# A change to a kernel

A Trainium2 kernel in raw Bass. Each change is traced through the code before it is run; then its result is given, and at the end why.

## The inputs

From the reference program:

~~~python
D_MODEL = 1024
BATCH = 1
SEQ = 256
DEPTH = 2
GRID_W = 64
CTX_LEN = 256
ROPE_BASE = 10000.0
EPS = 1e-6
N_MOD = 6
N_EVEN = (DEPTH + 1) // 2
N_ODD = DEPTH // 2
ATTN_BLK = 128
CONV_W = 4
CONV_PAD = (2, 1)
MLA_HEADS = 8
MLA_NOPE = 64
MLA_ROPE = 32
MLA_QK = MLA_NOPE + MLA_ROPE
MLA_V = 64
MLA_Q_RANK = 384
MLA_KV_RANK = 256
LRU_WIDTH = 512
LRU_BLOCKS = 8
LRU_BLOCK_DIM = LRU_WIDTH // LRU_BLOCKS
LRU_C = 8.0
AB_IN = MLA_Q_RANK + MLA_KV_RANK + MLA_ROPE + 2 * LRU_WIDTH
AB_OUT = MLA_HEADS * MLA_V + LRU_WIDTH
SWA_HEADS = 8
SWA_KV_HEADS = 2
SWA_HD = 64
WINDOW = 128
SSD_HEADS = 8
SSD_HD = 64
SSD_INNER = SSD_HEADS * SSD_HD
SSD_STATE = 128
SSD_GROUPS = 2
SSD_CHUNK = 128
SSD_CONV_DIM = SSD_INNER + 2 * SSD_GROUPS * SSD_STATE
CD_IN = SWA_HEADS * SWA_HD + 2 * SWA_KV_HEADS * SWA_HD + SSD_INNER + SSD_CONV_DIM + 2 * SSD_HEADS
CD_OUT = SWA_HEADS * SWA_HD + SSD_INNER
N_EXPERTS = 32
N_GROUPS = 4
EXPERTS_PER_GROUP = N_EXPERTS // N_GROUPS
TOP_K = 2
~~~

The reference program's inputs, by name, type and shape:

~~~text
x: float32 [1, 256, 1024]
c: float32 [1, 1024]
ctx: float32 [1, 256, 1024]
c_ctx: float32 [1024]
ada_w: float32 [2, 1024, 6144]
ada_b: float32 [2, 6144]
norm1_g: float32 [2, 1024]
norm2_g: float32 [2, 1024]
ab_w_in: float32 [1, 1024, 1696]
ab_w_out: float32 [1, 1024, 1024]
mla_q_norm_g: float32 [1, 384]
mla_w_q_up: float32 [1, 384, 768]
mla_kv_norm_g: float32 [1, 256]
mla_w_kv_up: float32 [1, 256, 1024]
mla_q_head_g: float32 [1, 96]
mla_k_head_g: float32 [1, 96]
lru_conv_w: float32 [1, 4, 512]
lru_conv_b: float32 [1, 512]
lru_w_a: float32 [1, 2, 8, 64, 64]
lru_b_a: float32 [1, 2, 512]
lru_w_x: float32 [1, 2, 8, 64, 64]
lru_b_x: float32 [1, 2, 512]
lru_lambda: float32 [1, 2, 512]
cd_w_in: float32 [1, 1024, 2320]
cd_w_out: float32 [1, 1024, 1024]
swa_q_head_g: float32 [1, 64]
swa_k_head_g: float32 [1, 64]
swa_sink: float32 [1, 8]
ssd_conv_w: float32 [1, 4, 1024]
ssd_conv_b: float32 [1, 1024]
ssd_a_log: float32 [1, 2, 8]
ssd_dt_bias: float32 [1, 2, 8]
ssd_d: float32 [1, 2, 8]
ssd_norm_g: float32 [1, 512]
router_w: float32 [1024, 32]
router_b: float32 [32]
moe_w_gate: float32 [2, 32, 1024, 512]
moe_w_up: float32 [2, 32, 1024, 512]
moe_w_down: float32 [2, 32, 512, 1024]
~~~

## The kernel

This version passes the check below. Parts that the changes do not touch are left out, as marked.

~~~python
import numpy as np
from contextlib import ExitStack
import concourse.bass as bass
from concourse import mybir
F32 = mybir.dt.float32
I32 = mybir.dt.int32
U32 = mybir.dt.uint32
ALU = mybir.AluOpType
ACT = mybir.ActivationFunctionType
AX = mybir.AxisListType
P = 128
D = 1024
KC = D // P
SEQ = 256
NT = 4
LT = SEQ // P
# ... lines 17 to 19 left out
BANK = 512
QR, KVR, RP = 384, 256, 32
NH, NOPE, QK, VD = 8, 64, 96, 64
# ... lines 23 to 27 left out
NE, NG, EPG, TOPK, DE = 32, 4, 8, 2, 512
MB = 32
MAXB = [(n * TOPK) // MB + NE for n in (2 * SEQ, SEQ)]
CB = P // MB
# ... lines 32 to 36 left out
        self.engine, self.sem, self.n = engine, sem, 0
    def step(self, ins):
        self.n += 1
        ins.then_inc(self.sem, 1)
        self.engine.wait_ge(self.sem, self.n)
# ... lines 42 to 46 left out
def cut(region, offset, *dims):
    n = int(np.prod(dims))
    flat = region[:, offset:offset + n]
    if len(dims) == 1:
        return flat
    names = "abcd"[:len(dims)]
    spec = f"p ({' '.join(names)}) -> p {' '.join(names)}"
    return flat.rearrange(spec, **{k: v for k, v in zip(names[1:], dims[1:])})
class Core:
    def __init__(self, nc, ctx, ins, outs):
# ... lines 57 to 63 left out
        self.ht_flat = sb("ht", NT * D)
        self.scr = sb("scratch", 15360)
        self.x = cut(self.x_flat, 0, NT, D)
        self.h = cut(self.h_flat, 0, NT, D)
        self.ht = cut(self.ht_flat, 0, KC, T)
        self.ident = sb("ident", P)
# ... lines 70 to 75 left out
        self.ps = [ctx.enter_context(nc.psum_tensor(f"bank{b}", [P, BANK], F32)) for b in range(8)]
        self.mod = nc.dram_tensor("mod", [2, 2 * NMOD * D], F32).ap()
        self.sorted_out = nc.dram_tensor("sorted_out", [(MAXB[0] + 1) * MB, D], F32).ap()
        self.act_chain = Chain(nc.scalar, self.sem("act_chain"))
        self.dve_chain = Chain(nc.vector, self.sem("dve_chain"))
        self.pool_chain = Chain(nc.gpsimd, self.sem("pool_chain"))
        self.stage_sems = []
    def sem(self, name):
        self.n_sem += 1
        handle = self.nc.alloc_semaphore(name=f"{name}_{self.n_sem}")
        self.stage_sems.append(handle)
        return handle
# ... lines 88 to 91 left out
    def bank(self, b, *dims):
        return cut(self.ps[b], 0, *dims)
    def hold_clock(self, out, n):
        width = out.shape[1] // P
        for _ in range(n):
            self.nc.tensor.matmul(out.rearrange("p (a f) -> p a f", f=P), self.ident[:],
                                  self.ident[:].unsqueeze(1).to_broadcast([P, width, P]), start=True, stop=True, skip_group_check=True)
class Modulation:
# ... lines 100 to 116 left out
        step, v = self.c.dve_chain.step, self.c.nc.vector
# ... lines 118 to 121 left out
    def load_weights(self, engine, a, done):
        layer, ch = self.chunks[a]
        w = self.c.i["ada_w"].rearrange("l (p k) m -> p l k m", k=KC)[:, layer]
        engine.dma_start(self.ring[a % len(self.ring)], w[:, :, ch * BANK:(ch + 1) * BANK]).then_inc(done, 16)
    def load_half_slot(self, engine, a, done):
        layer, ch = self.chunks[a]
        slot, half = ch // 2, a % 2
# ... lines 129 to 133 left out
        w, half = self.half_slot(a), a % 2
# ... lines 135 to 144 left out
    def load_tables(self, engine, done):
        i, Q = self.c.i, self.Q
        for q in range(Q):
# ... lines 148 to 152 left out
            for pair in range(len(self.scales) // 2):
                layer, ch = self.chunks[self.scales[2 * pair]]
                src = i[f"norm{ch // 6 + 1}_g"][layer].rearrange("(ch q n) -> q ch n", q=Q, n=P)[q]
                engine.dma_start(self.rows_of(self.gain, q, 2 * pair, 2 * pair + 2), src.partition_broadcast(2)).then_inc(done, 16)
    def product(self, a, bank, part=0):
# ... lines 158 to 163 left out
    def finish(self, a, bank, done, part=0):
        v = self.c.nc.vector
        row = self.bias[:, a * P:(a + 1) * P]
        last = v.tensor_tensor(row, self.c.ps[bank][:, part * P:part * P + P], row, ALU.add)
# ... lines 168 to 179 left out
def first_stage(c, md, first_chunk, other_chunks):
# ... lines 181 to 198 left out
    streams = [(c.ident[:], i["ident"]), (c.x[:, 0:LT, :], i["x"].rearrange("b (t p) d -> p (b t) d", p=P)),
# ... lines 200 to 204 left out
        c.sem(x) for x in ("ada_product", "ada_rows_copied", "ada_rows_turned", "shift_columns", "scale_columns"))
# ... lines 206 to 208 left out
    rows = cut(c.ring[0], 0, md.n, P)
    eps_set, means, roots, scaled, turned = (c.sem(x) for x in ("eps_set", "square_means", "roots_ready", "rows_scaled", "x_turned"))
# ... lines 211 to 221 left out
    with nc.Block() as block:
        @block.sync
        def _(sp):
            sp.dma_start(cond[:, 0, :], i["c"].rearrange("b (p k) -> p (b k)", k=KC)).then_inc(cond_in, 16)
            sp.dma_start(cond[:, 1, :], i["c_ctx"].rearrange("(p k) -> p k", k=KC)).then_inc(cond_in, 16)
            for a in range(md.n):
                md.load_half_slot(sp, a, w_in[a])
            sp.wait_ge(rows_t, 1)
            first_chunk(sp)
            other_chunks(sp)
        @block.scalar
        def _(act):
            for dst, src in streams + vectors:
                act.dma_start(dst, src).then_inc(loaded, 16)
            act.wait_ge(cond_in, 32)
            nc.scalar.activation(md.silu[:, :, :], cond[:, :, :], ACT.Silu).then_inc(cond_ready, 1)
            act.wait_ge(eps_set, 1)
            nc.scalar.activation(c.stat[:, NT + 1:NT + 2], eps, ACT.Sqrt)
            act.wait_ge(loaded, n_setup)
            for s in range(2):
                for t in range(s * LT, (s + 1) * LT):
                    nc.scalar.activation(c.h[:, t, :], c.x[:, t, :], ACT.Square, scale=D ** -0.5, accum_out=ss[:, t:t + 1]).then_inc(means, 1)
                act.wait_ge(means, (s + 1) * LT)
                of_stream = ss[:, s * LT:(s + 1) * LT]
                nc.scalar.activation(of_stream, of_stream, ACT.Sqrt, bias=eps).then_inc(roots, 1)
            act.wait_ge(shift_ready, 1)
            act.wait_ge(scale_ready, 2)
            for s in range(2):
                for b in (0, 2):
                    act.wait_ge(turned, turned_count(s, b))
                    for k in (2 * b, 2 * b + 1):
                        nc.scalar.activation(c.ht[:, k, s * W:(s + 1) * W], c.bank(4 * (1 - s) + b, 2, W)[:, k % 2, :], ACT.Identity,
                                             bias=modcol[:, s, 0, k:k + 1], scale=modcol[:, s, 1, k:k + 1])
        @block.tensor
        def _(pe):
# ... lines 257 to 260 left out
            def turn_rows(a):
                pe.wait_ge(rows_out, a + 1)
                nc.tensor.matmul(c.ps[2][:, a * P:(a + 1) * P], rows[:, a, :], c.ident[:], start=True, stop=True,
                                 skip_group_check=True).then_inc(rows_turned, 1)
# ... lines 265 to 330 left out
def mod_row(c, stream, layer, slot, n=1):
    at = (layer * NMOD + slot) * D
    return c.mod[stream, at:at + n * D].partition_broadcast(P)
# ... lines 334 to 338 left out
    nc, step = c.nc, c.dve_chain.step
# ... lines 340 to 342 left out
    nc, step = c.nc, c.dve_chain.step
# ... lines 344 to 356 left out
def conv_channels(c, dst, src, m, w_cols, b_col, width, streams=2):
    nc, step = c.nc, c.dve_chain.step
# ... lines 359 to 367 left out
    nc, step = c.nc, c.dve_chain.step
# ... lines 369 to 378 left out
    nc, step = c.nc, c.dve_chain.step
# ... lines 380 to 407 left out
        self.sp = [c.scr[:, 15272 + 8 * j:15280 + 8 * j] for j in range(3)]
# ... lines 409 to 422 left out
def project_lru_stage(c, m, w_in, md, ada_in):
    nc, i = c.nc, c.i
    S = c.sem
    cb = c.cols_ab
    NB = 4
# ... lines 428 to 441 left out
        S(x) for x in ("log_a_ready", "tanh_ready", "a_ready", "root_in_ready", "root_ready", "lru_gate_gelu"))
# ... lines 443 to 451 left out
    with nc.Block() as block:
        @block.sync
        def _(sp):
            for d in range(2):
                for g, name in enumerate(("lru_w_a", "lru_w_x")):
                    for half in range(2):
                        src = i[name][0, d].rearrange("(j two) r q -> two r j q", two=2)[half]
                        at = 64 * (half ^ g)
                        sp.dma_start(m.wg[64 * half:64 * half + 64, d, :, at:at + 64], src).then_inc(gates_in, 16)
            sp.wait_ge(product, 4)
            load_chunk(c, sp, i["ab_w_in"], w_in, CHUNKS_AB, 3)
            sp.wait_ge(cleared, 16 * len(parts))
            sp.dma_start(m.wq, i["mla_w_q_up"].rearrange("o (k p) n -> p (o k) n", p=P)).then_inc(up_in, 16)
            sp.dma_start(m.wkv, i["mla_w_kv_up"].rearrange("o (k p) n -> p (o k) n", p=P)).then_inc(up_in, 16)
            sp.wait_ge(product, 8)
            md.load_weights(sp, 0, ada_in[0])
            sp.wait_ge(scaled_in, 1)
            md.load_weights(sp, 1, ada_in[1])
        @block.gpsimd
        def _(pool):
            zero_pads(c, m.xrp, 4)
            pool.sem_inc(pads, 1)
            none, rows = c.scr[:, 10144:10144 + D], c.sorted_out.shape[0]
            nc.gpsimd.memset(none, 0.0).then_inc(zeros, 1)
            pool.wait_ge(zeros, 1)
            for r in parts:
                n = min(P, rows - r)
                pool.dma_start(c.sorted_out[r:r + n, :], none[0:n, :]).then_inc(cleared, 16)
            pool.wait_ge(cleared, 16 * len(parts))
        @block.tensor
        def _(pe):
# ... lines 483 to 498 left out
            def gates(n):
# ... lines 500 to 502 left out
                for g in range(2):
                    for half in range(2):
                        rows, to = slice(64 * half, 64 * half + 64), slice(64 * (half ^ g), 64 * (half ^ g) + 64)
# ... lines 506 to 520 left out
        def _(act):
# ... lines 522 to 528 left out
            for n in range(8):
# ... lines 530 to 537 left out
                if n % 2:
                    t = n // 2
                    act.wait_ge(out_v, t + 1)
                    rows = c.ps[(4 + t) % NB][:, 0:QR]
# ... lines 542 to 561 left out
            for t in range(NT):
                u = by_vector[-1] + 1 + t
                copy_out(u)
                latent, turned = (c.ps[u % NB][:, 0:KVR], c.ps[u % NB][:, KVR:KVR + RP])
# ... lines 566 to 635 left out
def mla_stage(c, m, md, ada_in, used, next_chunks):
    nc, i = c.nc, c.i
    S = c.sem
    lat_mean, lat_root, lat_norm, lat_turned, cq_t, ckv_t = (
        S(x) for x in ("latent_mean", "latent_root", "latent_normed", "latent_turned", "cq_turned_copied", "ckv_turned_copied"))
    up_squared, gains_set = S("up_squared"), S("gain_columns_set")
    up, up_out, mean_r, root_r, head_ready, head_turned, head_copied = (
        S(x) for x in ("up_product", "up_copied", "head_mean", "head_root", "head_ready", "head_turned", "head_t_copied"))
    query_turned = S("query_latent_turned")
    small_in, preset, tables_in, columns = S("mla_small_in"), S("mod_tables_preset"), S("mod_tables_in"), S("cond_columns")
# ... lines 646 to 649 left out
    rows = [w.rearrange("p (h f) -> p h f", h=NH) for w in m.work]
# ... lines 651 to 663 left out
        def _(sp):
            sp.dma_start(m.qg, row_bcast(i["mla_q_head_g"])).then_inc(small_in, 16)
            sp.dma_start(m.kg, row_bcast(i["mla_k_head_g"])).then_inc(small_in, 16)
            sp.dma_start(m.rope_flat, i["rope_ab"]).then_inc(small_in, 16)
            for j, name in enumerate(("mla_q_head_g", "mla_k_head_g")):
                col = i[name].rearrange("o (f one) -> (o f) one", one=1)
                sp.dma_start(m.gain_cols[0:NOPE, 2 * j:2 * j + 1], col[0:NOPE]).then_inc(small_in, 16)
                sp.dma_start(m.gain_cols[0:QK, 2 * j + 1:2 * j + 2], col).then_inc(small_in, 16)
            for a in range(2, md.n):
                if a >= R:
                    sp.wait_ge(ada_product, a - R + 1)
                md.load_weights(sp, a, ada_in[a % R])
            for load, freed in zip(next_chunks, (md.n - 3, md.n - 2, md.n)):
                sp.wait_ge(ada_product, freed)
                load(sp)
        @block.gpsimd
        def _(pool):
            for j in range(2):
                nc.gpsimd.memset(m.gain_cols[NOPE:QK, 2 * j:2 * j + 1], 1.0).then_inc(gains_set, 1)
                pool.wait_ge(gains_set, j + 1)
            md.preset_tables(preset)
            pool.wait_ge(preset, 2)
            md.load_tables(pool, tables_in)
            nc.clear_and_free_semaphores(used)
# ... lines 688 to 845 left out
def attention_stage(c, units, q_of, k_of, v_of, scale, dst_t, p, pt, sink=None, mask=None, sp_work=None, sp_end=None, md=None, out=None, store_rows=None, ada_in=None, freed=None, norm=None):
# ... lines 847 to 849 left out
    scored, masked, nmax_r, exp_r, p_ready, turned, pt_ready, product, out_r = (
        c.sem(x) for x in ("scored", "masked", "negative_max", "exp_done", "probs_ready", "probs_turned", "probs_t_copied", "pv_product", "attn_copied"))
# ... lines 852 to 868 left out
    with nc.Block() as block:
        @block.sync
        def _(sp):
            if store_rows:
                store_rows(sp)
            if out:
                out.load_gates(sp)
            load_tables(c, moe, sp)
            if md:
                R = len(md.ring)
                sp.wait_ge(ada_product, 1)
                md.load_weights(sp, R, ada_in[0])
            if sp_work:
                sp_work(sp)
            if freed:
                products, load = freed
                sp.wait_ge(out_product, products)
                load(sp)
            if md:
                for a in range(R + 1, md.n):
                    sp.wait_ge(ada_product, a - R + 1)
                    md.load_weights(sp, a, ada_in[a % R])
                sp.wait_ge(ada_done, md.n)
                md.store(sp, stored)
                if sp_end:
                    sp_end(sp)
                sp.wait_ge(stored, 16 * md.Q * len(md.segments))
        @block.gpsimd
        def _(pool):
            if md:
                md.preset_tables(preset)
                pool.wait_ge(preset, 2)
                md.load_tables(pool, tables_in)
# ... lines 902 to 959 left out
        def _(act):
# ... lines 961 to 972 left out
            for u in range(n):
                act.wait_ge(turned, u + 1)
# ... lines 975 to 977 left out
                nc.scalar.activation(pt[:, u % 4, k0:NT, :], c.bank(4 + u % 2, 4, P)[:, k0:NT, :], ACT.Copy).then_inc(pt_ready, 1)
# ... lines 979 to 989 left out
        def _(dve):
            step = c.dve_chain.step
            def maximum(u):
                h, t, k0 = units[u]
                dve.wait_ge(scored, u + 1)
# ... lines 995 to 1020 left out
            for u in range(n):
# ... lines 1022 to 1034 left out
                if u % 2:
# ... lines 1036 to 1040 left out
                    if j in out_after:
                        if out_before(j) == 0:
                            dve.wait_ge(out.gate_in, 16 * len(out.streams))
# ... lines 1044 to 1048 left out
RING = 3
YB = 4
class Output:
    def __init__(self, c, layer, tiles, after, left, wo, halves, gates_at, tmps_at, wo_in):
        self.c, self.layer, self.wo, self.halves, self.wo_in = c, layer, wo, halves, wo_in
        self.units = [(t, q) for t in tiles for q in range(2)]
        self.after, self.left = after, left
        self.gate_in = c.sem("out_gate_in")
        self.streams = sorted({t // LT for t in tiles})
        self.gates = [c.scr[:, gates_at + s * D:gates_at + (s + 1) * D] for s in self.streams]
        self.tmps = [c.scr[:, at:at + BANK] for at in tmps_at]
    def load_gates(self, engine):
        for s in self.streams:
            engine.dma_start(self.gates[s], mod_row(self.c, s, self.layer, 2)).then_inc(self.gate_in, 16)
# ... lines 1063 to 1068 left out
    def add(self, u, bank, tmp):
        (t, q), c, v = self.units[u], self.c, self.c.nc.vector
        cols = slice(q * BANK, (q + 1) * BANK)
        c.dve_chain.step(v.tensor_tensor(tmp, c.ps[bank][:], self.gates[t // LT][:, cols], ALU.mult))
        return v.tensor_tensor(c.x[:, t, cols], c.x[:, t, cols], tmp, ALU.add)
class MoE:
    def __init__(self, c, layer):
# ... lines 1076 to 1089 stand in the diff
        self.rw = cut(c.scr, 0, KC, NE)
        self.rb = c.scr[:, 256:288]
        self.count = c.scr[:, 288:320]
        self.before = cut(c.scr, 320, 2, P)
# ... lines 1094 to 1110 left out
        self.prior, self.spare = c.scr[:, 1960:1992], c.scr[:, 1992:2024]
        self.nb_col, self.key_col, self.prior_col, self.e_col, self.place_col, self.back_col = (c.scr[:, j:j + 1] for j in range(1950, 1956))
        self.modcol = cut(c.scr, 3024 if layer else 1868, 2, 2, KC)
        self.stack = c.scr[:, 1900:1932]
        self.steps = c.scr[:, 1932:1932 + nt * P // MB]
# ... lines 1116 to 1122 stand in the diff
            self.pick = cut(c.scr, 128, nt, MB)
            self.w_wide, self.match = (c.scr[:, at:at + TOPK * nt * P] for at in (1216, 1728))
            self.spread, self.gated, self.gate_rows = (c.scr[:, at:at + D // CB] for at in (2240, 2496, 2752))
            self.slot_col = c.scr[:, 3008:3009]
            self.cur, self.cur_first = (cut(c.scr, at, 2, nt) for at in (3012, 3016))
            self.sum_banks = [[c.ps[4 + 2 * t + half] for half in range(2)] for t in range(nt)]
# ... lines 1129 to 1133 left out
        self.xt = cut(c.scr, 576, KC, MB)
# ... lines 1135 to 1140 left out
        self.spare_down = {RING + a: (place, c.sem(f"spare_down_in{a}")) for a, place in enumerate(places[:1 + layer])}
        self.semaphores += [done for _, done in self.spare_down.values()]
        self.pair = cut(c.scr, 4096, NT, 2, D)
        self.gate = [c.ht[:, 0:4, s * LT * P:(s + 1) * LT * P] for s in range(2)]
def output_front_stage(c, m, tiles, ahead, out, sp_work):
    nc, nt = c.nc, m.nt
    S = c.sem
    product, taken = S("out_product"), S("out_added")
    means, roots, scaled, turned, ht_ready, ht_odd, h_ready = (
        S(x) for x in ("square_means", "roots_ready", "rows_scaled", "x_turned", "ht_ready", "ht_odd", "h_ready"))
    part_logits, part_copied, logits, scored, chosen, ranked, stacked = (
# ... lines 1152 to 1158 stand in the diff
        ahead_rows, ahead_col, places = c.ps[4][:, 0:NE], c.ps[5][0:NE, 0:1], c.bank(6, 3, NE)
    streams = range(nt // LT)
    last_stream = nt // LT - 1
    ss, rest = m.sum_sq, [t for t in tiles if t >= ahead]
    W = LT * P
    left_units = [out.units[u] for u, _ in out.left]
# ... lines 1165 to 1170 stand in the diff
            sp_work(sp)
            sp.wait_ge(product, left)
            load_matrix(c, m, sp, 1, 1, "moe_w_gate")
            if m.layer == 0:
# ... lines 1175 to 1198 stand in the diff
                if t >= first_tile:
                    act.wait_ge(taken, 2 * (t - first_tile) + 2)
# ... lines 1201 to 1203 left out
            def evict(s, banks):
                for b in banks:
                    act.wait_ge(turned, 4 * s + b + 1)
# ... lines 1207 to 1210 left out
            act.wait_ge(m.cols_in, 16 * len(streams))
# ... lines 1212 to 1217 left out
            for s in streams:
                act.wait_ge(part_logits, s + 1)
# ... lines 1220 to 1225 stand in the diff
                s = t // LT
                pe.wait_ge(scaled, t + 1)
                for b in range(4):
                    if s > 0 and t % LT == 0:
                        pe.wait_ge(ht_ready, 4 * (s - 1) + b + 1)
                    for k in (2 * b, 2 * b + 1):
                        last = nc.tensor.transpose(c.bank(4 + b, 2, LT, P)[:, k % 2, t % LT, :], c.h[:, t, k::KC], c.ident[:])
                    if t % LT == LT - 1:
                        last.then_inc(turned, 1)
            def part_product(s):
# ... lines 1236 to 1240 left out
                for i in range(KC // CB):
                    for q in range(CB):
                        k = q * (KC // CB) + i
# ... lines 1244 to 1249 stand in the diff
                    for ready in range(min(LT, first_tile)):
                        turn(ready)
# ... lines 1252 to 1255 left out
            pe.wait_ge(m.small_in, 64)
            for s in range(last_stream):
                part_product(s)
            c.hold_clock(c.ps[3][:], 1 if last_stream else 2)
            turn(last_tile)
            pe.wait_ge(taken, left)
            c.hold_clock(c.ps[3][:], 1)
            part_product(last_stream)
            pe.wait_ge(stacked, 1)
            for s in streams:
                pe.wait_ge(part_copied, s + 1)
# ... lines 1267 to 1284 stand in the diff
                last = nc.tensor.matmul(rank[:, t + 1:nt + 1, :], every, m.oh[:, t:t + 1, :].to_broadcast([P, nt - t, NE]),
                                        start=False, stop=t == nt - 1)
            last.then_inc(ranked, 1)
            if m.summed:
                pe.wait_ge(weights_ready, 1)
                for k in range(TOPK):
# ... lines 1291 to 1297 stand in the diff
            nc.tensor.matmul(ahead_col, m.ahead[0:NE, :], m.before[0:NE, 1, 0:1], start=True, stop=True).then_inc(load_ranks, 1)
            pe.wait_ge(h_ready, nt)
            pe.wait_ge(picked, 1)
            last = gather_rows(c, m, m.pick_0, range(early))
            if early == nt:
                last.then_inc(gathered, 1)
            pe.wait_ge(placed, 1)
            nc.tensor.matmul(places, m.before[0:NE, 1, :], m.sums[0:NE, :, :], start=True, stop=True).then_inc(sums_ready, 1)
            if early < nt:
                gather_rows(c, m, m.pick_0, range(early, nt)).then_inc(gathered, 1)
# ... lines 1308 to 1315 stand in the diff
        def _(dve):
# ... lines 1317 to 1324 left out
            v.tensor_reduce(m.stack, c.ident[:].rearrange("p (q e) -> p e q", e=MB), AX.X, ALU.add).then_inc(stacked, 1)
            dve.wait_ge(m.small_in, 64)
# ... lines 1327 to 1348 left out
            dve.wait_ge(out.gate_in, 16 * len(streams))
# ... lines 1350 to 1356 left out
            dve.wait_ge(m.cols_in, 16 * len(streams))
            for b in (1, 3):
                dve.wait_ge(turned, 4 * last_stream + b + 1)
# ... lines 1360 to 1363 left out
            dve.wait_ge(scored, 1)
# ... lines 1365 to 1420 left out
            if early == nt:
                dve.wait_ge(gathered, 1)
                turn_gathered(c, m).then_inc(first_turned, 1)
# ... lines 1424 to 1434 left out
def load_matrix(c, m, sp, e, j, name):
    at = slice(e, e + 1) if isinstance(e, int) else bass.ds(e, 1)
    if name == "moe_w_down":
        dst, src, done = m.down[j], c.i[name].rearrange("l e (p k) n -> l p e (k n)", k=DE // P), m.down_in[j]
    else:
        dst, src, done = m.gu[j][:, int(name == "moe_w_up")], c.i[name].rearrange("l e (p k) n -> l p e (k n)", k=KC), m.gu_in[j]
    sp.dma_start(dst.rearrange("p k n -> p (k n)"), src[m.layer][:, at, :].rearrange("p e n -> p (e n)")).then_inc(done, 16)
def load_half(c, m, sp, e, j, name, half, done):
    at = slice(e, e + 1) if isinstance(e, int) else bass.ds(e, 1)
    dst, k = (m.down[j], DE // P) if name == "moe_w_down" else (m.gu[j][:, int(name == "moe_w_up")], KC)
    n = dst.shape[2]
    src = c.i[name].rearrange("l e (p k) n -> l p e (k n)", k=k)[m.layer][:, at, half * k // 2 * n:(half + 1) * k // 2 * n]
    sp.dma_start(dst[:, half * k // 2:(half + 1) * k // 2, :].rearrange("p k n -> p (k n)"), src.rearrange("p e n -> p (e n)")).then_inc(done, 16)
# ... lines 1448 to 1453 left out
    for half in range(2):
# ... lines 1455 to 1460 left out
def load_gate_up(c, m, sp, e, j):
    load_matrix(c, m, sp, e, j, "moe_w_gate")
    load_matrix(c, m, sp, e, j, "moe_w_up")
# ... lines 1464 to 1472 stand in the diff
        sp.dma_start(m.modcol[:, s], c.mod[s, at:at + 2 * D].rearrange("(a p k) -> p a k", a=2, k=KC)).then_inc(m.cols_in, 16)
    load_router(c, m, sp)
    if m.summed:
        for q in range(CB):
            at = (m.layer * NMOD + 5) * D + q * (D // CB)
            sp.dma_start(m.gate_rows[MB * q:MB * q + MB, :], c.mod[0, at:at + D // CB].partition_broadcast(MB)).then_inc(m.gate_in, 16)
def load_router(c, m, sp):
    sp.dma_start(m.rw, c.i["router_w"].rearrange("(p k) e -> p k e", k=KC)).then_inc(m.small_in, 16)
    sp.dma_start(m.rb, c.i["router_b"].partition_broadcast(P)).then_inc(m.small_in, 16)
# ... lines 1482 to 1495 stand in the diff
                                c.bank(2, 16, NE)[:, 0:nt, :], ALU.mult, ALU.add))
    step(v.tensor_tensor(m.pairs, m.chosen, m.rank[:, 0:nt, :].unsqueeze(1).to_broadcast([P, TOPK, nt, NE]), ALU.mult))
    step(v.tensor_reduce(m.cur, m.pairs, AX.X, ALU.add))
    if m.summed:
# ... lines 1500 to 1502 left out
def experts_stage(c, m, used=()):
    nc, nt = c.nc, m.nt
    S = c.sem
    gathered, xt_ready, gu_first, gu_product, silu_r, hm_ready, hmt_ready, y_product, y_copied = (
        S(x) for x in ("rows_gathered", "rows_turned", "gate_up_first_half", "gate_up_product", "silu_ready", "hidden_ready", "hidden_turned",
                       "down_product", "block_out_copied"))
# ... lines 1509 to 1513 left out
    FQ, DQ = DE // CB, D // CB
# ... lines 1515 to 1520 left out
    with nc.Block() as block:
        @block.sync
        def _(sp):
            spare = range(RING, RING + len(m.spare_down))
# ... lines 1525 to 1561 left out
            for s in range(nt // LT):
                sp.dma_start(m.gate[s], mod_row(c, s, m.layer, 5).rearrange("p (k n) -> p k n", n=LT * P)).then_inc(m.gate_in, 16)
        if used:
            @block.gpsimd
            def _(pool):
                nc.clear_and_free_semaphores(list(used))
        @block.tensor
        def _(pe):
            def gather():
                gather_rows(c, m, m.pick, range(nt)).then_inc(gathered, 1)
# ... lines 1572 to 1578 stand in the diff
                    down_loads = rounds * 16
                place_0, place_last = (isinstance(e, int) and e == at for at in (0, NE - 1))
                first = 0 if place_0 else bound(pe, e, 0, last_block - 1)
                end = m.first_end if place_0 else bound(pe, e + 1, 1, last_block)
                gu_loads = rounds * 32 + 32 if j or isinstance(rounds, int) and rounds == 0 else rounds * 32 + 64
                gu_waits = [(w, 32) for w in m.last_gu_in] if place_last else [(m.gu_in[j], gu_loads), None]
                down_waits = [(w, 16) for w in m.last_down_in] if place_last else [(down_in, down_loads), None]
# ... lines 1586 to 1653 left out
        def _(dve):
# ... lines 1655 to 1661 left out
            def pick(n):
# ... lines 1663 to 1665 left out
                v.tensor_tensor(m.pick, m.hit[:, 0], m.hit[:, 1], ALU.add).then_inc(picked, 1)
# ... lines 1667 to 1683 left out
def experts_sum_stage(c, m, out):
    nc, nt = c.nc, m.nt
    S = c.sem
    gathered, xt_ready, gu_first, gu_product, silu_r, hm_ready, hmt_ready, y_product = (
        S(x) for x in ("rows_gathered", "rows_turned", "gate_up_first_half", "gate_up_product", "silu_ready", "hidden_ready", "hidden_turned", "down_product"))
# ... lines 1689 to 1694 left out
    FQ, DQ = DE // CB, D // CB
# ... lines 1696 to 1701 left out
    with nc.Block() as block:
        @block.sync
        def _(sp):
            spare = range(RING, RING + len(m.spare_down))
# ... lines 1706 to 1750 left out
        def _(pe):
            def gather():
                gather_rows(c, m, m.pick, range(nt)).then_inc(gathered, 1)
# ... lines 1754 to 1759 left out
            def add_block(n, stop, slots=False):
# ... lines 1761 to 1764 left out
                for turn in range(2):
                    if turn:
                        pe.wait_ge(half_added, n)
                    for q in range(CB):
                        t = (q + turn) % 2
                        last = nc.tensor.matmul(m.sum_banks[t][q // 2][:, q % 2 * DQ:(q % 2 + 1) * DQ], m.spread[MB * q:MB * q + MB, t * P:(t + 1) * P],
                                                m.gated[MB * q:MB * q + MB, :], start=False, stop=stop and turn == 1, skip_group_check=True)
                    last.then_inc(added if turn else half_added, 1)
# ... lines 1773 to 1779 stand in the diff
                    down_loads = rounds * 16
                place_0, place_last = (isinstance(e, int) and e == at for at in (0, NE - 1))
                first = 0 if place_0 else bound(pe, e, 0, last_block - 1)
                end = m.first_end if place_0 else bound(pe, e + 1, 1, last_block)
                gu_loads = rounds * 32 + 32 if j or isinstance(rounds, int) and rounds == 0 else rounds * 32 + 64
                gu_waits = [(w, 32) for w in m.last_gu_in] if place_last else [(m.gu_in[j], gu_loads), None]
                down_waits = [(w, 16) for w in m.last_down_in] if place_last else [(down_in, down_loads), None]
# ... lines 1787 to 1825 left out
        def _(act):
            act.wait_ge(slots_known, 1)
            nc.scalar.activation(m.w_wide, c.ps[3][:], ACT.Copy).then_inc(weights_wide, 1)
            n = total(act)
            with act.Fori(0, n) as b:
                act.wait_ge(gu_product, b + 1)
                nc.scalar.activation(m.sg, c.ps[1][:, 0:FQ], ACT.Silu).then_inc(silu_r, 1)
            act.wait_ge(added, n + 1)
            for t in range(nt):
                nc.scalar.activation(c.x[:, t, BANK:D], m.sum_banks[t][1][:], ACT.Copy).then_inc(copied[t], 1)
        @block.vector
        def _(dve):
# ... lines 1838 to 1845 left out
            def pick(n):
# ... lines 1847 to 1849 left out
                v.tensor_tensor(m.pick, m.hit[:, 0], m.hit[:, 1], ALU.add).then_inc(picked, 1)
# ... lines 1851 to 1869 left out
            dve.wait_ge(m.gate_in, 16 * CB)
            dve.sem_inc(gated, 1)
            n = total(dve)
            with dve.Fori(0, n) as b:
# ... lines 1874 to 1883 left out
                v.tensor_tensor(m.gated, c.ps[3][:, 0:DQ], m.gate_rows, ALU.mult).then_inc(gated, 1)
            dve.wait_ge(added, n + 1)
            for t in range(nt):
                v.tensor_copy(c.x[:, t, 0:BANK], m.sum_banks[t][0][:]).then_inc(copied[t], 1)
# ... lines 1888 to 1916 left out
        self.sp = [cut(c.scr, o + 128 + 64 * j, NT, 2 * SH) for j in range(3)]
# ... lines 1918 to 1940 left out
def combine_project_ssd_stage(c, mo, m, prefetch, w_in, load_wo, used):
    nc, i = c.nc, c.i
    S = c.sem
    QUERY, XBC, GATE = 4, 6, 14
    TILE_ORDER = (0, 1, QUERY, 2, 3, QUERY + 1)
    tiles, streams = range(NT), range(NT // LT)
# ... lines 1947 to 1950 left out
    cols_in, eps_set, means, roots, scaled, turned, act_evicted, dve_evicted = (
        S(x) for x in ("mod_columns_in", "eps_set", "square_means", "roots_ready", "rows_scaled", "x_turned", "ht_even", "ht_odd"))
# ... lines 1953 to 1958 left out
        S(x) for x in ("xs_turned", "xs_copied", "cumulated", "cb_product", "cb_masked", "row_broadcast", "exponent_ready", "decay_ready",
                       "mixer_ready", "pair_done", "y_done"))
    y_mean, y_root, y_sq, consts = S("y_mean"), S("y_root"), S("y_squares"), S("ones_set")
    kb_ready, to_end_ready, xdt_end, b_turned, b_copied, state_product, state_out, c_ready = (
        S(x) for x in ("kb_ready", "decay_to_end", "inputs_to_end", "b_turned", "b_copied", "state_product", "state_copied", "c_scaled"))
# ... lines 1964 to 1966 left out
        S(x) for x in ("head_mean", "head_root", "head_ready", "head_turned", "head_t_copied", "queries_copied"))
# ... lines 1968 to 2000 left out
        def _(sp):
            row = (mo.layer + 1) * NMOD * D
            for s in streams:
                sp.dma_start(modcol[:, s], c.mod[s, row:row + 2 * D].rearrange("(a p k) -> p a k", a=2, k=KC)).then_inc(cols_in, 16)
            for t in tiles:
                sp.wait_ge(gathered[t], 32)
            prefetch(sp)
            sp.dma_start(m.bias, i["ssd_dt_bias"].rearrange("o d h -> o (d h)")[0].partition_broadcast(P)).then_inc(steps_in, 16)
            sp.dma_start(m.alog, i["ssd_a_log"].rearrange("o d h -> o (d h)")[0].partition_broadcast(P)).then_inc(steps_in, 16)
            loads = [(m.tri, i["tri"].rearrange("p (a b) -> p a b", a=4)), (m.far, i["far"].rearrange("p (a b) -> p a b", a=2)),
                     (m.d2_flat, i["ssd_d"].rearrange("o d h -> o (d h)")[0].partition_broadcast(P)),
                     (m.qg, row_bcast(i["swa_q_head_g"])), (m.kg, row_bcast(i["swa_k_head_g"])), (m.rope_flat, i["rope_cd"]),
                     (m.sink, row_bcast(i["swa_sink"]))]
            sp.wait_ge(added, NT)
            for dst, src in loads:
                sp.dma_start(dst, src).then_inc(side, 16)
            sp.wait_ge(product, done(QUERY - 1))
            load_cd_chunk(c, sp, w_in, 3)
            sp.wait_ge(product, XBC)
            load_cd_chunk(c, sp, w_in, 4)
            sp.wait_ge(side, SMALL)
            sp.wait_ge(product, GATE + 4)
            load_wo(sp)
        @block.gpsimd
        def _(pool):
            for t in tiles:
                for k in range(TOPK):
                    pool.indirect_dma_start(mo.pair[:, t, k, :], None, c.sorted_out,
                                            bass.IndirectOffsetOnAxis(ap=c.slot[:, k * NT + t:k * NT + t + 1], axis=0)
                                            ).then_inc(gathered[t], 16)
            pool.wait_ge(added, LT)
            zero_pads(c, m.xbp, 8)
            pool.sem_inc(pads, 1)
            nc.gpsimd.memset(m.ones, 1.0).then_inc(consts, 1)
            nc.gpsimd.memset(m.eps, EPS).then_inc(consts, 1)
            nc.clear_and_free_semaphores(used)
            for n in range(NS):
                h, d = head_of(n)
                pool.wait_ge(e_exp, n + 1)
                nc.gpsimd.tensor_tensor(m.e[n % 6][:, LT, :], m.e[n % 6][:, LT, :], m.u[:, 6 + h // (SH // 2), 0:SEQ], ALU.mult).then_inc(c_ready, 1)
# ... lines 2041 to 2460 left out
def program(nc, ins, outs):
    with ExitStack() as ctx:
# ... lines 2463 to 2467 left out
        last = Modulation(c, [(1, 2, Modulation.CH)], [(c.ring[0], j * KC * BANK) for j in (0, 2, 1)],
                          c.ring[1][:, 8192:9984], c.ring[1][:, 9984:10240])
        everyone = range(NT)
        mo = MoE(c, 0)
# ... lines 2472 to 2481 left out
        used = c.done_semaphores([*mo.semaphores, *late_in])
# ... lines 2483 to 2487 left out
        after = {NH // 2 * (u // 2 + 1) + 2 + u % 2: (u, range(KC)) for u in range(2 * (NT - 1))}
        out = Output(c, 0, everyone, after, [(u, range(KC)) for u in range(2 * (NT - 1), 2 * NT)], m.wo, (m.attn_t, m.gr), 9120, (1344, 3072), wo_in)
        units = [(h, t, 0 if t < LT else LT) for t in everyone for h in range(NH)]
        attention_stage(c, units, lambda h, t: m.qt[0:QK, h, t * P:(t + 1) * P], lambda h: m.kt[0:QK, h, :],
# ... lines 2492 to 2498 stand in the diff
        experts_stage(c, mo, used)
# ... lines 2500 to 2503 left out
        done_moe, mo = mo, MoE(c, 1)
# ... lines 2505 to 2508 left out
        combine_project_ssd_stage(c, done_moe, m, first_chunks, w_in, load_wo, c.done_semaphores([*w_in, wo_in, *mo.semaphores]))
# ... lines 2510 to 2515 left out
        after = {0: (2, scan_half), 1: (3, scan_half), 2: (0, scan_half), 3: (1, scan_half), 5: (0, attn_half), 6: (1, attn_half)}
# ... lines 2517 to 2520 left out
        attention_stage(c, units, lambda h, t: m.qt[half_of(h), h // 2, t * P:(t + 1) * P], lambda h: m.kt[half_of(h), h // (NH // KVH), :],
                        lambda h, k: m.kv[:, k, KVH * HD + h // (NH // KVH) * HD:KVH * HD + (h // (NH // KVH) + 1) * HD],
                        HD ** -0.5, m.attn_t, m.p, m.pt, sink=m.sink, mask=lambda t: (1 - t, m.far[:, t, :]), sp_work=loads, out=out,
# ... lines 2524 to 2530 stand in the diff
INPUTS = ["x", "c", "ctx", "c_ctx", "ada_w", "ada_b", "norm1_g", "norm2_g", "ab_w_in", "ab_w_out", "mla_q_norm_g",
# ... lines 2532 to 2534 left out
          "router_w", "router_b", "moe_w_gate", "moe_w_up", "moe_w_down"]
# ... lines 2536 to 2566 left out
~~~

## The check

Each version is built for the chip and then run in the instruction-level simulator with its race detector on. The run must end, and the outputs must be finite and agree with the reference within bounds. A version can fail by a data race, a semaphore race, a deadlock, NaN or inf, wrong values, a read of memory that it has not written, or a refusal by the build. The simulator fills memory that was never written with NaN and refuses most reads of bytes that still belong to an earlier tile.

## Change 1, to the kernel above

~~~diff
--- before.py
+++ after.py
@@ -1076,14 +1076,13 @@
         self.layer = layer
         self.nt = nt = NT if layer == 0 else LT
         self.small_in = c.sem("router_in")
-        self.rows_in = c.sem("mod_rows_in")
         self.gate_in = c.sem("expert_gate_in")
         self.cols_in = c.sem("mod_columns_in")
         self.sum_sq, self.eps, self.loaded = c.stat[:, 40:44], c.stat[:, 44:45], c.stat[:, 45:46]
         self.gu_in = [c.sem(f"gate_up_in{j}") for j in range(RING)]
         self.down_in = [c.sem(f"down_in{j}") for j in range(RING)]
         self.last_gu_in, self.last_down_in = ([c.sem(f"last_{name}_{half}_in") for half in ("first", "second")] for name in ("gate_up", "down"))
-        self.semaphores = [self.small_in, self.rows_in, self.gate_in, self.cols_in, *self.gu_in, *self.down_in, *self.last_gu_in, *self.last_down_in]
+        self.semaphores = [self.small_in, self.gate_in, self.cols_in, *self.gu_in, *self.down_in, *self.last_gu_in, *self.last_down_in]
         slots = (c.ring[0], c.ring[1], c.scr[:, 3072:])
         self.gu = [cut(s, 0, 2, KC, DE) for s in slots]
         self.down = [cut(s, 2 * KC * DE, DE // P, D) for s in slots]
@@ -1116,7 +1115,6 @@
         self.part = c.scr[:, 2448:2448 + T]
         self.pairs = cut(c.scr, 2448, 2, nt, NE)
         self.over = cut(c.scr, 2448, NE, nt * P // MB)
-        self.rows = [cut(c.scr, 15360 - 2 * D * (nt // LT - s), 2, D) for s in range(nt // LT)]
         self.summed = layer == 1
         if self.summed:
             self.hit = cut(c.scr, 0, 2, nt, MB)
@@ -1152,7 +1150,7 @@
         S(x) for x in ("part_logits", "part_copied", "router_logits", "router_scores", "experts_chosen", "ranks", "ident_stacked"))
     compared, load_ranks, placed, sums_ready = (S(x) for x in ("loads_compared", "load_ranks", "experts_placed", "places_summed"))
     weights_ready, picked, gathered, bounds_out = (S(x) for x in ("row_weights_ready", "first_rows_picked", "first_rows_gathered", "bounds_written"))
-    early, first_turned = nt - nt // 4, S("first_rows_turned")
+    early, first_turned, rows_back = nt - nt // 4, S("first_rows_turned"), S("rows_turned_back")
     if m.summed:
         ahead_rows, ahead_col, places = c.ps[1][:, P:P + NE], c.ps[1][0:NE, P + 64:P + 65], c.bank(1, 3, NE)
     else:
@@ -1165,6 +1163,10 @@
     last_tile, first_tile, left = nt - 1, left_units[0][0], len(out.left)
     def spread(ap, n):
         return ap.unsqueeze(len(ap.shape)).to_broadcast([*ap.shape, n])
+    def back_banks(t):
+        if m.summed:
+            return ((6, 7), (2, 3))[t]
+        return (4, 5) if t % LT == 0 else (6, 7)
     with nc.Block() as block:
         @block.sync
         def _(sp):
@@ -1175,24 +1177,12 @@
                 load_matrix(c, m, sp, 1, 1, "moe_w_up")
                 sp.wait_ge(taken, left)
                 load_gate_up(c, m, sp, 2, 2)
-                sp.wait_ge(h_ready, LT)
             else:
                 sp.wait_ge(taken, left)
-            load_half(c, m, sp, 2, 2, "moe_w_down", 0, m.down_in[2])
+                load_matrix(c, m, sp, 2, 2, "moe_w_down")
             sp.wait_ge(part_logits, len(streams))
+            sp.wait_ge(rows_back, nt)
             load_spare_down(c, m, sp, RING)
-            sp.wait_ge(h_ready, nt)
-            load_half(c, m, sp, 2, 2, "moe_w_down", 1, m.down_in[2])
-        @block.gpsimd
-        def _(pool):
-            step = c.pool_chain.step
-            pool.wait_ge(m.rows_in, 16 * len(streams))
-            for t in tiles:
-                g = m.rows[t // LT]
-                pool.wait_ge(turned, 4 * (t // LT) + 4)
-                step(nc.gpsimd.tensor_tensor(c.h[:, t, :], c.h[:, t, :], g[:, 1, :], ALU.mult))
-                nc.gpsimd.tensor_tensor(c.h[:, t, :], c.h[:, t, :], g[:, 0, :], ALU.add).then_inc(h_ready, 1)
-            pool.wait_ge(h_ready, nt)
         @block.scalar
         def _(act):
             def root(t):
@@ -1220,6 +1210,11 @@
                 nc.scalar.activation(m.part[:, s * W:(s + 1) * W], c.ps[3 * s][:, 0:W], ACT.Copy).then_inc(part_copied, 1)
             act.wait_ge(logits, 1)
             nc.scalar.activation(m.sc[:, 0:nt, :], c.bank(1, 16, NE)[:, 0:nt, :], ACT.Sigmoid).then_inc(scored, 1)
+            for t in tiles:
+                act.wait_ge(rows_back, t + 1)
+                for half in range(2):
+                    last = nc.scalar.activation(c.h[:, t, half * BANK:(half + 1) * BANK], c.ps[back_banks(t)[half]][:], ACT.Copy)
+                last.then_inc(h_ready, 1)
         @block.tensor
         def _(pe):
             def turn(t):
@@ -1244,6 +1239,10 @@
                         last = nc.tensor.matmul(c.ps[3 * s][MB * q:MB * q + MB, 0:W], m.rw[:, k, :], c.ht[:, k, s * W:(s + 1) * W],
                                                 start=i == 0, stop=i == KC // CB - 1)
                 last.then_inc(part_logits, 1)
+            def begin_sums(t):
+                for half in range(2):
+                    nc.tensor.matmul(m.sum_banks[t][half][:], c.ident[:], c.x[:, t, half * BANK:(half + 1) * BANK], start=True, stop=False,
+                                     skip_group_check=True)
             for n, (t, q) in enumerate(left_units):
                 out.product(out.left[n][0], (n + 1) % 4, out.left[n][1]).then_inc(product, 1)
                 if n == (0 if last_stream else left - 1):
@@ -1267,18 +1266,18 @@
                 for t in range(s * LT, (s + 1) * LT):
                     last = nc.tensor.matmul(c.bank(1, 16, NE)[:, t, :], m.part[:, t * P:(t + 1) * P], m.stack, start=True, stop=True)
             last.then_inc(logits, 1)
+            for t in tiles:
+                if t >= LT:
+                    pe.wait_ge(h_ready, t - LT + 1)
+                for k in range(KC):
+                    last = nc.tensor.transpose(c.bank(back_banks(t)[k // 4], 4, P)[:, k % 4, :], c.ht[:, k, t * P:(t + 1) * P], c.ident[:])
+                last.then_inc(rows_back, 1)
             if m.summed:
-                for t in tiles:
-                    for half in range(2):
-                        nc.tensor.matmul(m.sum_banks[t][half][:], c.ident[:], c.x[:, t, half * BANK:(half + 1) * BANK], start=True, stop=False,
-                                         skip_group_check=True)
+                begin_sums(0)
+                pe.wait_ge(h_ready, nt)
             else:
-                pe.wait_ge(scored, 1)
-                c.hold_clock(c.ps[7][:], 6)
+                c.hold_clock(c.ps[0][:], 2)
             rank, prior, every = c.bank(2, 16, NE), m.before[:, 0, :], m.before[:, 1, :]
-            c.hold_clock(c.ps[0][:] if m.summed else c.ps[7][:], 4)
-            if m.summed:
-                c.hold_clock(c.ps[0][:, 0:2 * P], 1)
             pe.wait_ge(chosen, 1)
             nc.tensor.matmul(rank[:, 0:nt + 1, :], prior, m.oh_and_none, start=True, stop=False)
             for t in range(nt):
@@ -1291,7 +1290,7 @@
                     for t in tiles:
                         nc.tensor.matmul(c.bank(3, TOPK, nt, P)[:, k, t, :], c.wsel[:, k * NT + t:k * NT + t + 1].to_broadcast([P, P]), c.ident[:],
                                          start=True, stop=True)
-            spare = c.ps[1][:, 2 * P:4 * P] if m.summed else c.ps[7][:]
+            spare = c.ps[1][:, 2 * P:4 * P] if m.summed else c.ps[3][:]
             c.hold_clock(spare, 1 if m.summed else 2)
             pe.wait_ge(compared, 1)
             nc.tensor.matmul(ahead_rows, m.before[0:NE, 1, :], m.ahead[0:NE, :], start=True, stop=True)
@@ -1308,8 +1307,7 @@
             if early < nt:
                 c.hold_clock(spare[:, 0:2 * P], 1)
             else:
-                pe.wait_ge(first_turned, 1)
-                c.hold_clock(c.ps[0][:], 1)
+                begin_sums(1)
             pe.wait_ge(bounds_out, 1)
             m.first_end = pe.value_load(c.bound[0:1, 1:2], min_val=1, max_val=MAXB[m.layer])
         @block.vector
@@ -1464,9 +1462,6 @@
 def load_expert(c, m, sp, e, j):
     load_gate_up(c, m, sp, e, j)
     load_matrix(c, m, sp, e, j, "moe_w_down")
-def load_rows(c, m, sp):
-    for s in range(m.nt // LT):
-        sp.dma_start(m.rows[s].rearrange("p a b -> p (a b)"), mod_row(c, s, m.layer, 3, 2)).then_inc(m.rows_in, 16)
 def load_tables(c, m, sp):
     at = (m.layer * NMOD + 3) * D
     for s in range(m.nt // LT):
@@ -1482,14 +1477,14 @@
     sp.dma_start(m.count, c.i["count"]).then_inc(m.small_in, 16)
     sp.dma_start(m.before, c.i["before"].rearrange("p (a b) -> p a b", a=2)).then_inc(m.small_in, 16)
 def gather_rows(c, m, pick, tiles):
-    DQ = D // CB
     for t in tiles:
         for q in range(CB):
-            last = c.nc.tensor.matmul(c.ps[0][MB * q:MB * q + MB, 0:DQ], pick[:, t, :], c.h[:, t, q * DQ:(q + 1) * DQ],
+            last = c.nc.tensor.matmul(c.bank(0, KC, MB)[MB * q:MB * q + MB, :, :], pick[:, t, :],
+                                      c.h[:, t, :].rearrange("p (k d) -> p k d", k=KC)[:, :, q * MB:(q + 1) * MB],
                                       start=t == 0, stop=t == m.nt - 1)
     return last
 def turn_gathered(c, m):
-    return c.nc.vector.transpose(m.xt, c.bank(0, MB, KC).rearrange("p j k -> p k j"))
+    return c.nc.vector.transpose(m.xt, c.bank(0, KC, MB))
 def slots_of_rows(c, m):
     step, v, nt = c.dve_chain.step, c.nc.vector, m.nt
     step(v.scalar_tensor_tensor(m.rank[:, 0:nt, :], m.nb.unsqueeze(1).to_broadcast([P, nt, NE]), float(MB),
@@ -1572,7 +1567,7 @@
             def expert(e, j, rounds):
                 down, down_in = [m.down[j][:, k, :] for k in range(DE // P)], m.down_in[j]
                 if isinstance(rounds, int) and rounds == 0 or RING + j not in m.spare_down:
-                    down_loads = rounds * 16 + (32 if j == 2 else 16)
+                    down_loads = rounds * 16 + 16
                 elif isinstance(e, int) and e == RING + j:
                     (down, down_in), down_loads = m.spare_down[e], 32
                 else:
@@ -1773,7 +1768,7 @@
             def expert(e, j, rounds):
                 down, down_in = [m.down[j][:, k, :] for k in range(DE // P)], m.down_in[j]
                 if isinstance(rounds, int) and rounds == 0 or RING + j not in m.spare_down:
-                    down_loads = rounds * 16 + (32 if j == 2 else 16)
+                    down_loads = rounds * 16 + 16
                 elif isinstance(e, int) and e == RING + j:
                     (down, down_in), down_loads = m.spare_down[e], 32
                 else:
@@ -2492,7 +2487,7 @@
                         lambda h, k: m.v[:, k, h * VD:(h + 1) * VD], QK ** -0.5, m.attn_t, m.p, m.pt, sp_work=loads, sp_end=lambda sp: load_expert(c, mo, sp, 0, 0), md=last, out=out, store_rows=store_rows, ada_in=last_in,
                         norm=(mo, [(0, 2), (1, 4)], lambda t: c.h[:, t, :], len(units) - 3))
         def first_weights(sp):
-            load_rows(c, mo, sp)
+            load_matrix(c, mo, sp, 2, 2, "moe_w_down")
             load_matrix(c, mo, sp, 1, 1, "moe_w_down")
         used = c.done_semaphores([*mo.semaphores, wo_in, out.gate_in])
         output_front_stage(c, mo, everyone, 2, out, first_weights)
@@ -2524,7 +2519,6 @@
                         freed=(4, lambda sp: load_matrix(c, mo, sp, 1, 1, "moe_w_up")),
                         norm=(mo, [(0, 6)], lambda t: c.ht_flat[:, 3072:3072 + D], len(units) - 1))
         def first_weights(sp):
-            load_rows(c, mo, sp)
             load_matrix(c, mo, sp, 2, 2, "moe_w_up")
         output_front_stage(c, mo, range(LT), 1, out, first_weights)
         experts_sum_stage(c, mo, outs["out"])
~~~

### Trace

1. The diff, in order.
 - `MoE`: semaphore `rows_in` and the SBUF tables `m.rows` are removed.
 - `output_front_stage`: adds semaphore `rows_back` and `back_banks`. Layer 1 gives t0 (6,7) and t1 (2,3). Layer 0 gives even t (4,5) and odd t (6,7).
 - SP: `down[2]` loads whole, and `load_spare_down` waits on `rows_back` >= nt. The gpsimd block is removed.
 - ACT: copies the back banks into `c.h` and increments `h_ready`.
 - PE: `begin_sums`, back transposes of `c.ht`, moved or dropped `hold_clock` calls, layer 0 spare moved from bank 7 to bank 3, and `begin_sums(1)` in place of the `first_turned` wait.
 - `load_rows` is removed; `gather_rows` and `turn_gathered` get new layouts; `down_loads` becomes +16 in both experts stages; `first_weights` changes in both layers.

2. Does the new row layout give the same values? The forward turn reads `c.h[:, t, k::KC]`, so `ht[p, k, row]` holds feature 8p+k, evicted with the shift and scale. The back transpose puts row by p at `[:, k % 4, :]` of bank k//4, so `c.h[row, t, 128k+p]` is feature 8p+k, already modulated. `gather_rows` takes, for quadrant q, `[:, :, q*MB:(q+1)*MB]` of the (k d) view, giving `bank0[32q+j, k, m]` = feature 8(32q+m)+k. VectorE transposes 32x32 blocks, so `m.xt[32q+m, k, j]` holds p=32q+m. The old path had features 256q+8m+k, which is 8(32q+m)+k. These are the same values, and gate and up weights stay in (p k) order.

3. Are the gather's shapes and flags sound? The output is 32 partitions by 8x32 = 256 fp32, within one bank. The four q write four quadrants, and the first t carries `start`. The Trainium skill's PSUM page makes the clear per bank and quadrant, so q=1 does not clear q=0. Moving and stationary operands have 128 partitions each.

4. Does the early `down[2]` load overwrite live bytes? It starts at 3072+8192 = 11264 and is 4096 wide, ending at 15360. Layer 0's old `m.rows` covered 11264..15360 and was loaded from the same `first_weights`, so those bytes were already free then. In layer 1, old rows occupied 13312..15360 from `first_weights`; the full load now follows `sp.wait_ge(taken, left)`, where half 0 used to go. The count per first load is 16, matching `rounds * 16 + 16`.

5. Removed waits. The Pool block ordered writes of `c.h` after `turned`. Now ACT writes `c.h[t]` after `rows_back`, which PE issues after the `part_logits` products; those consume ht copied out of the turned banks, so PE has finished reading `c.h` in `turn`. SP's `h_ready` waits protected `m.rows`, which no longer exists. `load_spare_down` gains `sp.wait_ge(rows_back, nt)`, covering the new reads of `c.ht`. The spare places are left out.

6. Layer 1 banks. PE writes t0 to (6,7) and t1 to (2,3), then `begin_sums(0)` to 4 and 5, whose turned contents were already evicted for `part_product`. `pe.wait_ge(h_ready, nt)` with nt=2 then follows, before `rank` in bank 2, the weights in bank 3, and `begin_sums(1)` in 6 and 7. ACT's reads of those four banks are closed by that line. The layer 1 expressions `ahead_rows`, `ahead_col` and `places` sit in bank 1, away from the back banks.

7. Layer 0 banks, nt=4, LT=2. PE runs t=0 to (4,5) and t=1 to (6,7) with no wait. At t=2, `pe.wait_ge(h_ready, t - LT + 1)` asks for 1, so ACT has left 4 and 5. At t=3 it asks for 2, so ACT has left 6 and 7. After the loop PE knows `h_ready` >= 2 only; ACT's reads of t=2 in banks 4,5 and t=3 in 6,7 may still be pending.

8. What does PE write next in layer 0? `c.hold_clock(c.ps[0][:], 2)` uses bank 0, whose earlier reader is covered by the `part_copied` wait. Rank goes to bank 2, and spare is bank 3, likewise read out before. Then come `pe.wait_ge(compared, 1)` and `ahead_rows`, which in this layer is `c.ps[4][:, 0:NE]`, followed by `ahead_col` in `c.ps[5][0:NE, 0:1]`. Only after these stands `pe.wait_ge(h_ready, nt)`.

9. Does `chosen` or `compared` carry ACT's third copy? ACT signals `scored`, then enters the copy loop; nothing after `scored` on ACT increments anything but `h_ready`. The router chain on DVE starts from `dve.wait_ge(scored, 1)`, which precedes the copies. `ranked` is PE's own increment. The DVE lines 1365 to 1420 are left out, but the diff does not alter them, and the router comparison needs loads and ranks rather than `c.h`. No printed line passes `h_ready` >= 3 to PE before the bank 4 write.

10. The conflict: ACT reads `c.ps[4][:]` and `c.ps[5][:]` for t=2 while PE may write columns 0:32 of bank 4 and column 0 of bank 5. The PSUM page says a TensorE write and a ScalarE read of one bank and quadrant must be guarded by semaphore. In practice the DVE chain is long and ACT probably finishes first, so values may be right; the ordering is still absent. `places` in bank 6 comes after the `h_ready` nt wait and is safe.

11. Deadlock? ACT needs `logits`, then `rows_back` 1 and 2; PE supplies both without `h_ready`. PE at t=2 and t=3 needs only copies already enabled. SP needs `rows_back` 4, and PE does not wait for the spare load here. The chain ends.

12. Weighing: layout, counts, SBUF ranges and layer 1 banks close. Layer 0 leaves ACT's t=2 reads of banks 4 and 5 unordered with `ahead_rows` and `ahead_col`; the `h_ready` wait sits two matmuls too late. The forecast is that the race detector reports a PSUM race there, unless an unprinted DVE wait supplies the order.

Verdict before the run: it fails with a data race (chance of passing: 14 in 100).

### Result

The version failed with a data race.

~~~text
PsumBankConflict: PSUM bank conflict (core 0): PE WRITE(bank4) and the earlier Activation READ(bank4) both use PSUM bank 4, partitions 0-31, and nothing orders them: the earlier instruction is Activation instruction #249 and engine PE is only synchronized with Activation instructions through #248.
Prior Instruction I-3362 : ACT Activation wait:S[rows_turned_back_142]>=3 out=[dt.float32@sb_h_set+2048:[[4096, 128], [1, 512]]] in=[dt.float32@bank4_set:[[512, 128], [1, 512]], 0, 1, 0] func=ActivationFunctionType.Copy 
Current Instruction I-3500 :  PE Matmult wait:S[loads_compared_133]>=1 out=[dt.float32@bank4_set:[[512, 128], [1, 32]]] in=[dt.float32@sb_scratch_set+2160:[[15360, 32], [1, 32]], dt.float32@sb_scratch_set+448:[[15360, 32], [1, 128]]] start_tensor_calc=True stop_tensor_calc=True tile_size=(32, 128) tile_position=(0, 0) 
~~~

## Trying a fix

Step 10 found it. Activation #249 (I-3362) is ACT's t=2 copy from bank 4; `h_ready` >= 2 ties PE only through #248 before `ahead_rows` (I-3500). Moving the `h_ready` nt wait before `ahead_rows` also covers `ahead_col` in bank 5.

~~~diff
--- before.py
+++ after.py
@@ -1294,7 +1294,7 @@
             c.hold_clock(spare, 1 if m.summed else 2)
             pe.wait_ge(compared, 1)
+            pe.wait_ge(h_ready, nt)
             nc.tensor.matmul(ahead_rows, m.before[0:NE, 1, :], m.ahead[0:NE, :], start=True, stop=True)
             nc.tensor.matmul(ahead_col, m.ahead[0:NE, :], m.before[0:NE, 1, 0:1], start=True, stop=True).then_inc(load_ranks, 1)
-            pe.wait_ge(h_ready, nt)
             pe.wait_ge(picked, 1)
             last = gather_rows(c, m, m.pick_0, range(early))
~~~

All four increments of `h_ready` precede `ahead_rows`, so ACT has left banks 4 to 7 before PE reuses any of them; `places` and the gather stay behind the same wait. ACT needs only `rows_back`, which PE raised earlier, so no cycle arises. Layer 1 already passed this count. The remaining risk is a second fault hidden by the first: the spare places, the left-out DVE lines or a later stage. Chance of passing: 85 in 100.

The patched version passed the check.

The run confirms that `h_ready` >= nt before `ahead_rows` cures the fault in the simulator; the patched version was not run on a chip. For banks 4 and 5 alone, 3 would do; nt also orders both matmuls after ACT's t=3 copies. The forecast's "before PE reuses any of them" holds only after the loop: at t=2 and t=3 PE rewrites banks 4 to 7 on `h_ready` 1 and 2.

## Why change 1 failed

The deciding rule is from the Trainium skill's PSUM page: guard by bank and quadrant. A TensorE write and a ScalarE read of one bank and quadrant that overlap in time raise `PSUM_COLLISION`, and the read mostly returns wrong data, so results on a chip could be wrong; no run shows whether they overlap in time. A write that landed before the read would also replace columns 0:32 of bank 4, which ACT copies into `c.h`. Before the change, Pool, which has no PSUM access, produced `h_ready`, and no back copies read bank 4 or 5.

The trace in hindsight. Step 9 decided it, with 7 and 8. Step 9 rested partly on the left-out DVE lines; the message settles that they bring PE no order as far as the t=2 copies. Step 10's "ACT probably finishes first" is a guess, not run. Step 5's spare places and step 6's evictions before `begin_sums(0)` rest on left-out lines; the patched version's pass raised no objection in the simulator to either. Step 10 also named bank 5 for `ahead_col`; the message shows bank 4 only, and the moved wait covers both. Step 11's no-deadlock reading agrees with the pass.

To carry over. When a change reuses PSUM banks as a staging area between engines, list the next access to each bank and quadrant after the loop and check that some chain of waits orders it after the other engines' final accesses there, not just those of the banks' previous round.
